# Pairing the cached-key score units at every second mix strip, with the matching key-load schedule on the sync queue

A Trainium2 kernel in raw Bass, reviewed for correctness before it was run.

## The reference

~~~python
import jax, jax.numpy as jnp
from jax import lax
import numpy as np
D_MODEL = 1024
BATCH = 1
SEQ = 256
DEPTH = 2
DEC_BATCH = 8
DEC_SEQ = 4
PAST_LEN = 1024
PAGE_SIZE = 128
HEAD_DIM = 64
DIL_PAIRS = ((128, 1), (512, 4), (2048, 16))
N_DIL = len(DIL_PAIRS)
H_A = D_MODEL // 2 // HEAD_DIM
H_B = D_MODEL // 2 // HEAD_DIM
H_BKV = 2
G_B = H_B // H_BKV
SWA_WINDOW = 128
H_R = 4
DK_R = D_MODEL // H_R
DV_R = 2 * DK_R
RET_CHUNK = 128
D_FF = 4 * D_MODEL
ROPE_THETA = 10000.0
BLOCK = 128
NORM_EPS = 1e-6
GN_EPS = 1e-5
NEG_INF = -1e30
N_EVEN = (DEPTH + 1) // 2
N_ODD = DEPTH // 2
A_COLS = N_DIL * 3 * H_A * HEAD_DIM
B_Q = H_B * HEAD_DIM
B_KV = H_BKV * HEAD_DIM
MIX_IN = A_COLS + B_Q + 2 * B_KV
MIX_OUT = (H_A + H_B) * HEAD_DIM
RET_QK = H_R * DK_R
RET_V = H_R * DV_R
RET_IN = 2 * RET_QK + 2 * RET_V
kernel_name = 'hybrid_dilated_swa_retention_decoder_step'
def _rmsnorm(x, g):
    xf = x.astype(jnp.float32)
    y = xf * lax.rsqrt(jnp.mean(xf * xf, axis=-1, keepdims=True) + NORM_EPS)
    return (y * g.astype(jnp.float32)).astype(x.dtype)
def _rope(x, pos):
    dh = x.shape[-1]
    half = dh // 2
    inv = ROPE_THETA ** (-jnp.arange(half, dtype=jnp.float32) * (2.0 / dh))
    ang = jnp.asarray(pos, jnp.float32)[:, None] * inv[None, :]
    ang = ang.reshape((x.shape[1],) + (1,) * (x.ndim - 3) + (half,))
    c, s = jnp.cos(ang), jnp.sin(ang)
    xf = x.astype(jnp.float32)
    x1, x2 = xf[..., :half], xf[..., half:]
    return jnp.concatenate([x1 * c - x2 * s, x2 * c + x1 * s], axis=-1).astype(x.dtype)
def _attend(q, k, v, mask, sink=None):
    qf = q.astype(jnp.float32) * (q.shape[-1] ** -0.5)
    s = jnp.einsum('...qhgd,...khd->...hgqk', qf, k.astype(jnp.float32))
    s = jnp.where(mask, s, NEG_INF)
    m = jnp.max(s, axis=-1)
    if sink is not None:
        sk = sink.astype(jnp.float32)[:, :, None]
        m = jnp.maximum(m, sk)
    p = jnp.exp(s - m[..., None])
    l = jnp.sum(p, axis=-1)
    if sink is not None:
        l = l + jnp.exp(sk - m)
    o = jnp.einsum('...hgqk,...khd->...qhgd', p, v.astype(jnp.float32))
    l_q = jnp.moveaxis(l, -1, -3)
    o = o / l_q[..., None]
    lse = jnp.moveaxis(m, -1, -3) + jnp.log(l_q)
    return o.astype(q.dtype), lse
def _banded(q, k, v, window_back, sink=None):
    N, L, Hk, G, Dh = q.shape
    nb = -(-L // BLOCK)
    Lp = nb * BLOCK
    qb = jnp.pad(q, ((0, 0), (0, Lp - L), (0, 0), (0, 0), (0, 0))).reshape(N, nb, BLOCK, Hk, G, Dh)
    def blocks(x):
        xp = jnp.pad(x, ((0, 0), (BLOCK, Lp - L), (0, 0), (0, 0)))
        return jnp.concatenate([xp[:, :Lp].reshape(N, nb, BLOCK, Hk, Dh),
                                xp[:, BLOCK:].reshape(N, nb, BLOCK, Hk, Dh)], axis=2)
    kb, vb = blocks(k), blocks(v)
    blk = np.arange(nb)[:, None, None]
    i = np.arange(BLOCK)[None, :, None]
    j = np.arange(2 * BLOCK)[None, None, :]
    diff = i + BLOCK - j
    mask = (diff >= 0) & (diff <= window_back) & (blk * BLOCK - BLOCK + j >= 0)
    mask = mask[None, :, None, None]
    o, lse = _attend(qb, kb, vb, mask, sink)
    return o.reshape(N, Lp, Hk, G, Dh)[:, :L], lse.reshape(N, Lp, Hk, G)[:, :L]
def _dilated_prompt(q, k, v, dil, span):
    N, S, H, Dh = q.shape
    Ls = S // dil
    def to_res(x):
        return x.reshape(N, Ls, dil, H, Dh).swapaxes(1, 2).reshape(N * dil, Ls, H, Dh)
    o, lse = _banded(to_res(q)[:, :, :, None], to_res(k), to_res(v), span)
    o = o[:, :, :, 0].reshape(N, dil, Ls, H, Dh).swapaxes(1, 2).reshape(N, S, H, Dh)
    lse = lse[:, :, :, 0].reshape(N, dil, Ls, H).swapaxes(1, 2).reshape(N, S, H)
    return o, lse
def _ab_project(h, w_in, pos):
    N, L, _ = h.shape
    z = h @ w_in
    za = z[..., :A_COLS].reshape(N, L, N_DIL, 3, H_A, HEAD_DIM)
    qa = _rope(za[:, :, :, 0], pos)
    ka = _rope(za[:, :, :, 1], pos)
    va = za[:, :, :, 2]
    zb = z[..., A_COLS:]
    qb = _rope(zb[..., :B_Q].reshape(N, L, H_BKV, G_B, HEAD_DIM), pos)
    kb = _rope(zb[..., B_Q:B_Q + B_KV].reshape(N, L, H_BKV, HEAD_DIM), pos)
    vb = zb[..., B_Q + B_KV:].reshape(N, L, H_BKV, HEAD_DIM)
    return qa, ka, va, qb, kb, vb
def _ab_merge(oa_list, lse_list, ob, w_out):
    lse = jnp.stack(lse_list, axis=2)
    wts = jax.nn.softmax(lse, axis=2)
    oa = jnp.sum(wts[..., None] * jnp.stack(oa_list, axis=2).astype(jnp.float32), axis=2).astype(ob.dtype)
    N, L = oa.shape[:2]
    y = jnp.concatenate([oa.reshape(N, L, H_A * HEAD_DIM), ob.reshape(N, L, H_B * HEAD_DIM)], axis=-1)
    return y @ w_out
def _ab_prompt(h, pos, w_in, w_out, sinks):
    S = h.shape[1]
    qa, ka, va, qb, kb, vb = _ab_project(h, w_in, pos)
    oa_list, lse_list, rows = [], [], []
    for g, (win, dil) in enumerate(DIL_PAIRS):
        o, lse = _dilated_prompt(qa[:, :, g], ka[:, :, g], va[:, :, g], dil, win // dil)
        oa_list.append(o)
        lse_list.append(lse)
        wb = min(win, S)
        rows.append(jnp.stack([ka[:, S - wb:, g], va[:, S - wb:, g]], axis=2))
    ob, _ = _banded(qb, kb, vb, SWA_WINDOW - 1, sinks.reshape(H_BKV, G_B))
    wb = min(SWA_WINDOW, S)
    swa_rows = jnp.stack([kb[:, S - wb:], vb[:, S - wb:]], axis=2)
    return _ab_merge(oa_list, lse_list, ob, w_out), rows, swa_rows
def _ab_sample(h, pos, dil_caches, cache_swa, w_in, w_out, sinks):
    T = h.shape[1]
    qa, ka, va, qb, kb, vb = _ab_project(h, w_in, pos)
    oa_list, lse_list, rows = [], [], []
    for g, (win, dil) in enumerate(DIL_PAIRS):
        cache = dil_caches[g]
        wb = cache.shape[1]
        m = np.arange(win // dil + 1)
        idx = wb + np.arange(T)[:, None] - dil * m[None, :]
        from_new = idx >= wb
        valid = idx >= 0
        kv_new = jnp.stack([ka[:, :, g], va[:, :, g]], axis=2)
        g_cache = cache[:, np.clip(idx, 0, wb - 1)]
        g_new = kv_new[:, np.clip(idx - wb, 0, T - 1)]
        kv = jnp.where(from_new[None, :, :, None, None, None], g_new, g_cache)
        mask = valid.reshape(1, T, 1, 1, 1, -1)
        o, lse = _attend(qa[:, :, g][:, :, None, :, None, :], kv[:, :, :, 0], kv[:, :, :, 1], mask)
        oa_list.append(o[:, :, 0, :, 0])
        lse_list.append(lse[:, :, 0, :, 0])
        rows.append(kv_new)
    wb = cache_swa.shape[1]
    kc = jnp.concatenate([cache_swa[:, :, 0], kb], axis=1)
    vc = jnp.concatenate([cache_swa[:, :, 1], vb], axis=1)
    kpos = PAST_LEN - wb + np.arange(wb + T)
    diff = np.asarray(pos)[:, None] - kpos[None, :]
    mask = ((diff >= 0) & (diff <= SWA_WINDOW - 1))[None, None, None]
    ob, _ = _attend(qb, kc, vc, mask, sinks.reshape(H_BKV, G_B))
    swa_rows = jnp.stack([kb, vb], axis=2)
    return _ab_merge(oa_list, lse_list, ob, w_out), rows, swa_rows
def _retention(q, k, v, state):
    N, L, H, Dk = q.shape
    Dv = v.shape[-1]
    C = RET_CHUNK if L % RET_CHUNK == 0 else L
    nc = L // C
    log_g = jnp.log(1.0 - 2.0 ** (-5.0 - jnp.arange(H, dtype=jnp.float32)))
    ii = jnp.arange(C, dtype=jnp.float32)
    diff = ii[:, None] - ii[None, :]
    decay = jnp.where(diff >= 0, jnp.exp(jnp.maximum(diff, 0.0)[None] * log_g[:, None, None]), 0.0)
    q_dec = jnp.exp((ii + 1.0)[:, None] * log_g[None, :])
    k_dec = jnp.exp((C - 1.0 - ii)[:, None] * log_g[None, :])
    c_dec = jnp.exp(C * log_g)
    def to_chunks(x):
        return x.astype(jnp.float32).reshape(N, nc, C, H, x.shape[-1]).swapaxes(0, 1)
    def step(S, xs):
        qc, kc, vc = xs
        a = jnp.einsum('nihd,njhd->nhij', qc, kc) * decay[None]
        o = (jnp.einsum('nhij,njhe->nihe', a, vc)
             + jnp.einsum('nihd,nhde->nihe', qc * q_dec[None, :, :, None], S))
        S = c_dec[None, :, None, None] * S + jnp.einsum('njhd,njhe->nhde', kc * k_dec[None, :, :, None], vc)
        return S, o
    S, o = lax.scan(step, state.astype(jnp.float32), (to_chunks(q), to_chunks(k), to_chunks(v)))
    return o.swapaxes(0, 1).reshape(N, L, H, Dv), S
def _ret_mixer(h, pos, state, w_in, w_out):
    N, L, _ = h.shape
    z = h @ w_in
    q = _rope(z[..., :RET_QK].reshape(N, L, H_R, DK_R), pos)
    k = _rope(z[..., RET_QK:2 * RET_QK].reshape(N, L, H_R, DK_R), pos) * (DK_R ** -0.5)
    v = z[..., 2 * RET_QK:2 * RET_QK + RET_V].reshape(N, L, H_R, DV_R)
    gate = z[..., 2 * RET_QK + RET_V:]
    o, S = _retention(q, k, v, state)
    mu = jnp.mean(o, axis=-1, keepdims=True)
    var = jnp.mean(jnp.square(o - mu), axis=-1, keepdims=True)
    o = (o - mu) * lax.rsqrt(var + GN_EPS)
    y = (jax.nn.silu(gate.astype(jnp.float32)) * o.reshape(N, L, RET_V)).astype(h.dtype)
    return y @ w_out, S
def _mlp(h, w1, w2):
    a = jax.nn.relu(h @ w1)
    return (a * a) @ w2
def setup_inputs(seed: int = 0) -> dict:
    key = jax.random.key(seed)
    ks = jax.random.split(key, 15)
    def nrm(k, shape, scale):
        return jax.random.normal(k, shape, jnp.float32) * scale
    return {
        'x_prompt': nrm(ks[0], (BATCH, SEQ, D_MODEL), 1.0),
        'x_sample': nrm(ks[1], (DEC_BATCH, DEC_SEQ, D_MODEL), 1.0),
        'cache_dil_w128': nrm(ks[2], (N_EVEN, DEC_BATCH, min(DIL_PAIRS[0][0], PAST_LEN), 2, H_A, HEAD_DIM), 1.0),
        'cache_dil_w512': nrm(ks[3], (N_EVEN, DEC_BATCH, min(DIL_PAIRS[1][0], PAST_LEN), 2, H_A, HEAD_DIM), 1.0),
        'cache_dil_w2048': nrm(ks[4], (N_EVEN, DEC_BATCH, min(DIL_PAIRS[2][0], PAST_LEN), 2, H_A, HEAD_DIM), 1.0),
        'cache_swa': nrm(ks[5], (N_EVEN, DEC_BATCH, min(SWA_WINDOW, PAST_LEN), 2, H_BKV, HEAD_DIM), 1.0),
        'state_ret': nrm(ks[6], (N_ODD, DEC_BATCH, H_R, DK_R, DV_R), 0.5),
        'norm_gains': 1.0 + nrm(ks[7], (DEPTH, 4, D_MODEL), 0.05),
        'w_in_mix': nrm(ks[8], (N_EVEN, D_MODEL, MIX_IN), D_MODEL ** -0.5),
        'w_out_mix': nrm(ks[9], (N_EVEN, MIX_OUT, D_MODEL), MIX_OUT ** -0.5),
        'attn_sinks': nrm(ks[10], (N_EVEN, H_B), 1.0),
        'w_in_ret': nrm(ks[11], (N_ODD, D_MODEL, RET_IN), D_MODEL ** -0.5),
        'w_out_ret': nrm(ks[12], (N_ODD, RET_V, D_MODEL), RET_V ** -0.5),
        'w_ff1': nrm(ks[13], (DEPTH, D_MODEL, D_FF), D_MODEL ** -0.5),
        'w_ff2': nrm(ks[14], (DEPTH, D_FF, D_MODEL), D_FF ** -0.5),
    }
def reference(x_prompt, x_sample, cache_dil_w128, cache_dil_w512, cache_dil_w2048, cache_swa, state_ret,
              norm_gains, w_in_mix, w_out_mix, attn_sinks, w_in_ret, w_out_ret, w_ff1, w_ff2):
    xp, xs = x_prompt, x_sample
    dil_caches = (cache_dil_w128, cache_dil_w512, cache_dil_w2048)
    dil_p = [[] for _ in DIL_PAIRS]
    dil_s = [[] for _ in DIL_PAIRS]
    swa_p, swa_s, ret_p, ret_s = [], [], [], []
    pos_p = np.arange(xp.shape[1])
    pos_s = PAST_LEN + np.arange(xs.shape[1])
    for layer in range(DEPTH):
        gn = norm_gains[layer]
        hp = _rmsnorm(xp, gn[0])
        hs = _rmsnorm(xs, gn[0])
        if layer % 2 == 0:
            e = layer // 2
            mp, rows_p, sw_p = _ab_prompt(hp, pos_p, w_in_mix[e], w_out_mix[e], attn_sinks[e])
            ms, rows_s, sw_s = _ab_sample(hs, pos_s, [c[e] for c in dil_caches], cache_swa[e],
                                          w_in_mix[e], w_out_mix[e], attn_sinks[e])
            for g in range(N_DIL):
                dil_p[g].append(rows_p[g])
                dil_s[g].append(rows_s[g])
            swa_p.append(sw_p)
            swa_s.append(sw_s)
        else:
            o = layer // 2
            zero_state = jnp.zeros((xp.shape[0], H_R, DK_R, DV_R), jnp.float32)
            mp, st_p = _ret_mixer(hp, pos_p, zero_state, w_in_ret[o], w_out_ret[o])
            ms, st_s = _ret_mixer(hs, pos_s, state_ret[o], w_in_ret[o], w_out_ret[o])
            ret_p.append(st_p.astype(state_ret.dtype))
            ret_s.append(st_s.astype(state_ret.dtype))
        xp = xp + _rmsnorm(mp, gn[1])
        xs = xs + _rmsnorm(ms, gn[1])
        xp = xp + _rmsnorm(_mlp(_rmsnorm(xp, gn[2]), w_ff1[layer], w_ff2[layer]), gn[3])
        xs = xs + _rmsnorm(_mlp(_rmsnorm(xs, gn[2]), w_ff1[layer], w_ff2[layer]), gn[3])
    return (xp, xs,
            jnp.stack(dil_p[0]), jnp.stack(dil_s[0]),
            jnp.stack(dil_p[1]), jnp.stack(dil_s[1]),
            jnp.stack(dil_p[2]), jnp.stack(dil_s[2]),
            jnp.stack(swa_p), jnp.stack(swa_s),
            jnp.stack(ret_p), jnp.stack(ret_s))
_drawn_inputs = setup_inputs
def setup_inputs(seed=0):
    import zlib
    import numpy as np
    out = dict(_drawn_inputs(seed))
    spreads = {}
    factors = {}
    for name, (base, spread) in spreads.items():
        noise = np.random.default_rng([zlib.crc32(name.encode()), seed]).standard_normal(out[name].shape)
        drawn = base * np.exp(spread * noise) if base else spread * noise
        out[name] = __import__('jax').numpy.asarray(drawn.astype(out[name].dtype))
    for name, factor in factors.items():
        out[name] = (out[name] * factor).astype(out[name].dtype)
    return out
~~~

## The kernel before

This version passed the check below.

Parts that the change does not touch are left out, as marked.

~~~python
from contextlib import ExitStack
import numpy as np
import concourse.bass as bass
from concourse import mybir
F32 = mybir.dt.float32
F32R = mybir.dt.float32r
ALU = mybir.AluOpType
ACT = mybir.ActivationFunctionType
ds = bass.ds
P = 128
D = 1024
KT = D // P
SEQ = 256
NB, NT = 8, 4
NS = NB * NT
T = SEQ + NS
PAST = 1024
HD = 64
HALF = HD // 2
NH = 8
NG = 3
DILS = (1, 4, 16)
WINS = (128, 512, 2048)
NBR = NG + 1
NHR, DK, DV = 4, 256, 512
DFF = 4 * D
SC = 256
RAWS = 4
SPL = 2
HALF_STRIP = KT * SC // 2
GBUF = 2
ROW_PAD = 4
EPS = 1e-6
GN_EPS = 1e-5
NEG = -1e30
SCALE = HD ** -0.5
NKT = 8
CD = (NKT - 1) * P
CW = NKT * P
CB = ((1, 0, 512), (2, 512, 256), (0, 768, P), (3, CD, P))
CLOAD = 1024
CL = 4
NG_D = NB // 4
SROW = CW + P
CPART = 512
KSLOTS = 2
N_CUNIT = 16
N_Q, N_KV, N_BKV, N_MIXOUT, N_FF, N_RETIN, N_RETOUT = 8, 12, 1, 4, 16, 24, 8
S_Q = 0
S_KV = S_Q + N_Q
S_BKV = S_KV + N_KV
S_MIXOUT = S_BKV + N_BKV
S_FF1A = S_MIXOUT + N_MIXOUT
S_FF2A = S_FF1A + N_FF
S_RETIN = S_FF2A + N_FF
S_RETOUT = S_RETIN + N_RETIN
S_FF1B = S_RETOUT + N_RETOUT
S_FF2B = S_FF1B + N_FF
N_STRIPS = S_FF2B + N_FF
Q_ORDER = (1, 2, 0, 3)
MIX_ORDER = (2, 3, 4, 5, 0, 1, 6, 7, 20, 8, 9, 12, 13, 16, 17, 10, 11, 14, 15, 18, 19)
P_BKV, P_K, P_V = 8, 9, 15
USER = tuple(range(10)) + (11,) + tuple(range(13, 23))
K_AT = tuple(range(3, 15)) + (18, 18, 19, 19)
C_AT = 7 * (8, 9) + (1, 2) + (3, 8, 9, 0, 5, 7, 1, 2, 4, 6, 3, 8, 9, 0, 4, 6)
V_STEP = ((), (1, 2), (3, 4), (5, 6, 7), (), (9, 10, 11), (12, 13, 14), (15,), ())
V_PART = (NKT - 1,) + tuple(range(NKT - 1))
def _head_strips(h):
    return 4 + h, h, 8 + 2 * h, 9 + 2 * h
RET_ORDER = (_head_strips(0) + _head_strips(1) + (16, 17) + _head_strips(2) + (18, 19) + _head_strips(3)
             + (20, 21, 22, 23))
P_V_END = (3, 7, 13, 19)
HEAD_AT = (4, 9, 14, 20)
GATE_AT = (10, 16, 22)
RET_RAW = 4
U_AT = (4, 4, 7, 11, 11, 12, 13, 16, 16, 17, 18, 21, 21, 22, 23, 25)
U_SLOTS = 3
OUT_ORDER = (0, 1, 4, 6, 2, 3, 5, 7)
OUT_BANK = (0, 2, 6, 4)
POST_NORM = ((0, 1), (0, 3), (1, 1), (1, 3))
X_GROUPS = ((0, 1), (1, 1), (2, 2), (4, 2), (6, 2))
X_LAST = ((0, 2), (2, 2), (4, 2), (6, 2))
N_RUN = (10, 13)
N_RUN_FIRST = 14
N_RUN_ROWS = 4
N_RUN_OUT = 11
HALF_COUNT = (1, 3, 4, 6)
C_GAIN = 0
C_SINKP = C_GAIN + 64
C_SINKD = C_SINKP + 16
C_KDEC = C_SINKD + 4
C_EPS = C_KDEC + 8
C_GNEPS = C_EPS + 1
C_HEAD = C_GNEPS + 1
N_COL = C_HEAD + 4
GAMMA = [1.0 - 2.0 ** (-5.0 - h) for h in range(NHR)]
def build_program(nc, wst, x_in, cols, trig, mats, pmask, dmask, rmask, qkdec, kcache, vcache, state,
                  x_out, k_out, v_out, pstate_out, sstate_out):
    with ExitStack() as ctx:
        def sem(name):
            return ctx.enter_context(nc.semaphore(name))
        def sb(name, shape, dt=F32, scope=ctx):
            return scope.enter_context(nc.sbuf_tensor(name, shape, dt))
        raw = sb("raw", [P, RAWS, KT * SC])
        with ExitStack() as held:
            w_area = sb("w_area", [P, 2 * SPL, KT * SC], F32, held)
        wH = sb("wH", [P, SPL, KT * SC], F32R)
        wL = sb("wL", [P, SPL, KT * SC], F32R)
        x = sb("x", [P, KT, T])
        hH_rows = sb("hH", [P, KT, T + ROW_PAD], F32R)
        hL_rows = sb("hL", [P, KT, T + ROW_PAD], F32R)
        hH, hL = hH_rows[:, :, 0:T], hL_rows[:, :, 0:T]
        y = sb("y", [P, KT, T])
        sqacc = sb("sqacc", [P, 4, T])
        sq, acc = sqacc[:, 0:2, :], sqacc[:, 2:4, :]
        norms = sb("norms", [P, 4, T])
        sumsq, rms, rs_post, rs_pre = (norms[:, i, :] for i in range(4))
        tmp = sb("tmp", [P, 2, T])
        tok = sb("tok", [P, 6])
        trigs = sb("trigs", [P, 4, T])
        trig_sb, trigR = trigs[:, 0:2, :], trigs[:, 2:4, :]
        col = sb("col", [P, N_COL])
        scratch = sb("scratch", [P, 1])
        mat = sb("mat", [P, 7, P])
        NVT = 4 * NG + 1
        with ExitStack() as mix:
            qT = sb("qT", [P, 4 * NBR, T], F32, mix)
            kT = sb("kT", [P, 4 * NBR, T], F32, mix)
            vtok = sb("vtok", [P, 2, NVT * P], F32, mix)
            vnew = tmp[:, :, :].rearrange("p a t -> p (a t)")[:, 0:NH * HD]
            pm = sb("pm", [P, NBR, 2 * P], F32, mix)
            dm = sb("dm", [P, CW], F32, mix)
            dm_new = trig_sb[:, 0, 0:NG_D * P]
            cache_sb = sb("cache_sb", [P, KSLOTS, 4 * CPART], F32, mix)
            vT = sb("vT", [P, NVT, T], F32, mix)
            small = sb("small", [P, 4, 10], F32, mix)
            ob_sb = dm[:, :].rearrange("p (g c) -> p g c", g=NG_D)
            dsm = tmp[:, :, :].rearrange("p a t -> p (a t)")[:, 512:512 + 20 * NG_D].rearrange("p (g c) -> p g c", g=NG_D)
            nt_sb = acc.rearrange("p a t -> p (a t)")[:, 0:NG_D * P]
            sp_sb = y[:, :, :].rearrange("p k t -> p (k t)").rearrange("p (g c) -> p g c", g=NG_D)
            st_sb = sp_sb
            kz = y[:, 0, :]
            vT_flat = vT[:, :, :].rearrange("p a t -> p (a t)")
            PW = 9 * P
            p_bufs = [vT_flat[:, 0:PW], vT_flat[:, PW:2 * PW], sqacc[:, :, :].rearrange("p a t -> p (a t)"),
                      norms[:, :, :].rearrange("p a t -> p (a t)")]
            pt_bufs = [a.rearrange("p (b c) -> p b c", b=3)
                       for a in (vT_flat[:, 2 * PW:3 * PW], trigs[:, :, :].rearrange("p a t -> p (a t)"))]
            vtok_flat = vtok[:, :, :].rearrange("p a t -> p (a t)")
            def qz(br, s):
                i = 2 * br + s
                at = (vtok_flat[:, 512 * i:512 * i + 512] if i < 6
                      else (tmp if i == 6 else norms[:, 0:2, :]).rearrange("p a t -> p (a t)")[:, 0:512])
                return at.rearrange("p (z c) -> p z c", z=2)
            def cslot(n):
                i = C_AT[n]
                at = raw[:, i, :] if i < 4 else w_area[:, i - 4, :] if i < 8 else cache_sb[:, i - 8, :]
                return at.rearrange("p (q c) -> p q c", q=4)
        with ExitStack() as ffs:
            aH = sb("aH", [P, 4 * KT, T], F32R, ffs)
            aL = sb("aL", [P, 4 * KT, T], F32R, ffs)
            relu_sb = sb("relu_sb", [P, 2, 2, T], F32, ffs)
            a_sb = sb("a_sb", [P, 2, T], F32, ffs)
        with ExitStack() as ret:
            with ExitStack() as r1:
                vTr = sb("vTr", [P, 4 * NHR, T], F32, r1)
                gate = sb("gate", [P, 4 * NHR, T], F32, r1)
            with ExitStack() as r2:
                yH = sb("yH", [P, 4 * NHR, T], F32R, r2)
                yL = sb("yL", [P, 4 * NHR, T], F32R, r2)
                qr = sb("qr", [P, 4, T], F32, r2)
                kr = sb("kr", [P, 4, T], F32, r2)
                sslot = sb("sslot", [P, 2, 4 * DV], F32, r2)
                vtok_r = sb("vtok_r", [P, 2, DV], F32, r2)
                ktok_r = sb("ktok_r", [P, 2, DK], F32, r2)
                vpad = sb("vpad", [P, 4, 8, NS], F32, r2)
                kpad = sb("kpad", [P, 2, 8, NS], F32, r2)
                rm = sb("rm", [P, NHR, T], F32, r2)
                kst = sb("kst", [P, 2, DK], F32R, r2)
                vst = sb("vst", [P, 2, DV], F32R, r2)
                ps_sb = sb("ps_sb", [P, 2, DV], F32, r2)
            vtok_s = mat[0:NS, 3:7, :].rearrange("p a c -> p (a c)")
            os_sb = ps_sb[:, 0, :]
            trig_flat = trig_sb[:, :, :].rearrange("p a t -> p (a t)")
            at_sb = trig_flat[:, 0:13 * NS]
            dec_q = trig_flat[:, 13 * NS:17 * NS].rearrange("p (h c) -> p h c", h=NHR)
            kd = sumsq[:, 0:2 * NS].rearrange("p (z c) -> p z c", z=2)
            dec_k = sumsq[:, 2 * NS:6 * NS].rearrange("p (h c) -> p h c", h=NHR)
            qpad = tmp
            own_q = tmp[:, :, 0:2 * 132].rearrange("p z (g r) -> p z g r", g=2)[:, :, :, 0:P].rearrange(
                "p z g (q c) -> p z g q c", q=4)[:, :, :, :, 0:NT]
            o_sb = y[:, 0:4, :]
            oc_sb = y[:, 4:8, :]
            def unit(u):
                at = sslot[:, u % U_SLOTS, :] if u % U_SLOTS < 2 else raw[:, 0, :]
                return at.rearrange("p (n e) -> p n e", n=4)
        banks = ctx.enter_context(nc.psum_tensor("banks", [P, 8, 512], F32))
        def G(j):
            return banks[:, 2 * (j % 2):2 * (j % 2) + 2, 0:T]
        def pair(u):
            return banks[:, 2 * u:2 * u + 2, 0:T]
        def mix_bank(j):
            return pair(j) if j in (2, 3) else G(j)
        def both(a):
            return a.unsqueeze(1).broadcast_to([P, 2, T])
        ident, mean_d, mean_v = mat[:, 0, :], mat[:, 1, :], mat[:, 2, :]
        MS = banks[:, 7, 0:T]
        MSC, TOKENS = banks[:, 7, 0:3], (0, P, T - P)
        eps, gn_eps = col[:, C_EPS:C_EPS + 1], col[:, C_GNEPS:C_GNEPS + 1]
        S26 = banks[:, 2:7, :].rearrange("p a c -> p (a c)")
        def late(u):
            if u >= NH:
                return banks[:, 2 + u % 2, 0:256]
            return S26[:, 0:768] if u % 2 == 0 else S26[:, 1792:2560]
        def early(u):
            if u >= NH:
                return banks[:, 2 + u % 2, 256:384]
            return S26[:, 768:1152] if u % 2 == 0 else S26[:, 1408:1792]
        def rounds(u):
            return 3 * (u + 1) if u < NH else 3 * NH + u - NH + 1
        def o_bank(p):
            return banks[:, 4, P:P + SEQ]
        def out_y(j):
            return banks[:, OUT_BANK[j]:OUT_BANK[j] + 2, 0:T]
        def raw_slot(at):
            p = at - S_RETIN
            return 1 + (p - RET_RAW) % 3 if RET_RAW <= p < N_RETIN else at % RAWS
        def own_head(g, hp, e):
            r = slice(64 * e, 64 * e + 64)
            src = banks[r, 5:7, hp * P:hp * P + P].rearrange("p m (n s t h) -> p m n s t h", n=4, s=2, t=NT)
            return (lambda dst: dst[r, :, SEQ + 16 * g:SEQ + 16 * g + 16].rearrange(
                        "p (m k) (n t) -> p m k n t", m=2, t=NT)[:, :, hp, :, :],
                    src[:, :, :, hp // 2, :, 2 * (hp % 2) + e])
        def gain(layer, norm, k):
            c = C_GAIN + (4 * layer + norm) * KT + k
            return col[:, c:c + 1]
        cols_in, mats_in, x_landed, trig_in, mask_in, rmask_in = map(
            sem, ("cols_in", "mats_in", "x_landed", "trig_in", "mask_in", "rmask_in"))
        w_landed = [sem(f"w_landed{i}") for i in range(RAWS)]
        h_round, l_split, strip_used = map(sem, ("h_round", "l_split", "strip_used"))
        g_dve, y_copied, g_act = map(sem, ("g_dve", "y_copied", "g_act"))
        hx_round, hx_split = map(sem, ("hx_round", "hx_split"))
        sq_sum, ms_done, rms_done, rs_done = map(sem, ("sq_sum", "ms_done", "rms_done", "rs_done"))
        t_done, x_done = map(sem, ("t_done", "x_done"))
        rope_mul, rope_out, trigR_done, kz_done, sel_done = map(
            sem, ("rope_mul", "rope_out", "trigR_done", "kz_done", "sel_done"))
        v_turned, v_tok, k_stored, v_stored = map(sem, ("v_turned", "v_tok", "k_stored", "v_stored"))
        scored, masked, max_scaled, negmax, exp_done, l_done, p_norm, p_turned, pt_copied, pv_done = map(sem, (
            "scored", "masked", "max_scaled", "negmax", "exp_done", "l_done", "p_norm", "p_turned", "pt_copied",
            "pv_done"))
        o_round, o_split, q_zero, q_spread = map(sem, ("o_round", "o_split", "q_zero", "q_spread"))
        c_landed = [sem(f"c_landed{i}") for i in range(10)]
        pick_round, pick_split = sem("pick_round"), sem("pick_split")
        c_used, v_new, d_newmasked, v_stored2 = map(sem, ("c_used", "v_new", "d_newmasked", "v_stored2"))
        d_newT, d_newcopied, d_newrow, d_masked, d_max, d_max2, d_negmax, d_exp, d_l, d_norm, d_pturned, d_ptcopied = map(
            sem, ("d_newT", "d_newcopied", "d_newrow", "d_masked", "d_max", "d_max2", "d_negmax", "d_exp", "d_l",
                  "d_norm", "d_pturned", "d_ptcopied"))
        d_ocopA, d_ocopB, d_oturned = map(sem, ("d_ocopA", "d_ocopB", "d_oturned"))
        relu_sq, a_round, a_split = map(sem, ("relu_sq", "a_round", "a_split"))
        fin = sem("fin")
        half_round, half_split = sem("half_round"), sem("half_split")
        half_landed, x_landed2, x0_sum, xsq0 = map(sem, ("half_landed", "x_landed2", "x0_sum", "xsq0"))
        mix_round, mix_split = sem("mix_round"), sem("mix_split")
        d_valcopied = sem("d_valcopied")
        low_split = sem("low_split")
        on_diagonal, rs_spread = sem("on_diagonal"), sem("rs_spread")
        half_used, sq_half, xsq2, x_sum = map(sem, ("half_used", "sq_half", "xsq2", "x_sum"))
        gated, sqrt_loaded = sem("gated"), sem("sqrt_loaded")
        s_landed = [sem(f"s_landed{i}") for i in range(U_SLOTS)]
        s_stored = [sem(f"s_stored{i}") for i in range(U_SLOTS)]
        rw_landed = [sem(f"rw_landed{i}") for i in range(3)]
        o_paired, o_summed, o_added, centred = map(sem, ("o_paired", "o_summed", "o_added", "centred"))
        r_dec, r_zero, r_padH, r_padL, r_turned, r_tok, r_pturned, r_stack = map(
            sem, ("r_dec", "r_zero", "r_padH", "r_padL", "r_turned", "r_tok", "r_pturned", "r_stack"))
        os_copied, os_turned, o_copied = map(sem, ("os_copied", "os_turned", "o_copied"))
        r_scored, r_decayed, r_state, r_scopied, r_out, r_sread, r_outer, r_updated = map(
            sem, ("r_scored", "r_decayed", "r_state", "r_scopied", "r_out", "r_sread", "r_outer", "r_updated"))
        y_gated, gn_mean, gn_sq, gn_rms, gn_rs, yr_round, yr_split, ps_stored = map(
            sem, ("y_gated", "gn_mean", "gn_sq", "gn_rms", "gn_rs", "yr_round", "yr_split", "ps_stored"))
        block = ctx.enter_context(nc.Block())
        RET_GROUP = {4: 0, 5: 1, 6: 2, 7: 3}
        def landed(at):
            p = at - S_RETIN
            if RET_RAW <= p < N_RETIN:
                return rw_landed[(p - RET_RAW) % 3], (p - RET_RAW) // 3 + 1
            return w_landed[at % RAWS], at // RAWS + 1 - (0 if p < RET_RAW else (N_RETIN - RET_RAW) // RAWS)
        NU = 2 * NH
        GD_FF1A, GD_RET, GD_FF1B = 23, 39, 63
        def loop(eng, first, count, body, peel=0):
            assert count % RAWS == 0
            for i in range(peel):
                for u in range(RAWS):
                    body(RAWS * i + first + u, u, i)
            if peel < count // RAWS:
                with eng.Fori(peel, count // RAWS) as i:
                    for u in range(RAWS):
                        body(RAWS * i + (first + u), u, i)
        @block.sync
        def _(sp):
            sp.dma_start(col[:, :], cols).then_inc(cols_in, 16)
            for c, arrived, k, arrived2 in ((slice(0, HALF_STRIP), half_landed, slice(0, KT // 2), x_landed),
                                            (slice(HALF_STRIP, KT * SC), w_landed[0], slice(KT // 2, KT), x_landed2)):
                sp.dma_start(raw[:, 0, c], wst[MIX_ORDER[0]][:, c]).then_inc(arrived, 16)
                sp.dma_start(x[:, k, :], x_in[:, k, :]).then_inc(arrived2, 16)
            sp.dma_start(raw[:, 1, :], wst[MIX_ORDER[1]]).then_inc(w_landed[1], 16)
            sp.dma_start(mat[:, :, :], mats).then_inc(mats_in, 16)
            for s in range(2, RAWS):
                sp.dma_start(raw[:, s, :], wst[MIX_ORDER[s]]).then_inc(w_landed[s], 16)
            sp.dma_start(trig_sb[:, :, :], trig[0]).then_inc(trig_in, 16)
            def strip(s, slot):
                sp.wait_ge(l_split, s - RAWS + 1)
                sp.dma_start(raw[:, slot, :], wst[ds(s, 1)].rearrange("a p n -> (a p) n")).then_inc(w_landed[slot], 16)
            def key_load(k):
                hf, g, j = k // 8, k // CL % NG_D, k % CL
                sp.dma_start(cslot(k), kcache[4 * g:4 * g + 4, j, :, CPART * hf:CPART * hf + CPART].rearrange("n p k -> p n k")
                             ).then_inc(c_landed[C_AT[k]], 16)
            def value_load(k):
                g, i = k // 8, V_PART[k % 8]
                sp.dma_start(cslot(N_CUNIT + k),
                             vcache[4 * g:4 * g + 4, i // 2, :, CPART * (i % 2):CPART * (i % 2) + CPART].rearrange(
                                 "n p k -> p n k")).then_inc(c_landed[C_AT[N_CUNIT + k]], 16)
            def strips(first, end):
                whole = (end - first) // RAWS * RAWS
                if whole:
                    loop(sp, first, whole, lambda s, u, i: strip(s, (first + u) % RAWS))
                for s in range(first + whole, end):
                    strip(s, s % RAWS)
            for k in range(KSLOTS):
                key_load(k)
            for s in range(RAWS, S_MIXOUT):
                sp.wait_ge(l_split, s - RAWS + 1)
                sp.dma_start(raw[:, s % RAWS, :], wst[MIX_ORDER[s]]).then_inc(w_landed[s % RAWS], 16)
                if s == RAWS:
                    sp.dma_start(dm[:, :], dmask[:, 0:CW]).then_inc(mask_in, 16)
                if s == RAWS + 1:
                    sp.wait_ge(trigR_done, 1)
                    sp.dma_start(dm_new[:, :], dmask[:, CW:CW + NG_D * P]).then_inc(mask_in, 16)
                if s == RAWS + 2:
                    sp.dma_start(pm[:, :, :], pmask).then_inc(mask_in, 16)
                if K_AT[0] + 5 <= s <= K_AT[11] + 5:
                    sp.wait_ge(c_used, s - 6 - KSLOTS + 1)
                    key_load(s - 6)
            for s in (17, 18):
                sp.wait_ge(l_split, s + 1)
                key_load(s - 3)
            sp.wait_ge(l_split, 20)
            value_load(0)
            for k in (1, 2):
                sp.wait_ge(c_used, 12 + k)
                value_load(k)
            sp.wait_ge(l_split, 21)
            value_load(3)
            sp.wait_ge(strip_used, S_MIXOUT - 1)
            value_load(4)
            value_load(5)
            for k in (6, 7):
                sp.wait_ge(c_used, 9 + k)
                value_load(k)
            sp.wait_ge(strip_used, S_MIXOUT)
            value_load(8)
            value_load(9)
            for k in range(10, 14):
                sp.wait_ge(c_used, N_CUNIT + k - 9)
                value_load(k)
            for s, after in ((S_MIXOUT, 6), (S_MIXOUT + 1, 7)):
                sp.wait_ge(c_used, N_CUNIT + after + 1)
                strip(s, s % RAWS)
            for k, after in ((14, 8), (15, 9)):
                sp.wait_ge(c_used, N_CUNIT + after + 1)
                value_load(k)
            for s, after in ((S_MIXOUT + 2, 10), (S_MIXOUT + 3, 13)):
                sp.wait_ge(c_used, N_CUNIT + after + 1)
                strip(s, s % RAWS)
            strips(S_MIXOUT + N_MIXOUT, S_RETIN)
            for s in range(S_RETIN, S_RETIN + RET_RAW):
                sp.wait_ge(l_split, s - RAWS + 1)
                sp.dma_start(raw[:, s % RAWS, :], wst[S_RETIN + RET_ORDER[s - S_RETIN]]).then_inc(w_landed[s % RAWS], 16)
            sp.wait_ge(strip_used, S_RETIN)
            sp.dma_start(trig_sb[:, :, :], trig[1]).then_inc(trig_in, 16)
            sp.dma_start(rm[:, :, :], rmask).then_inc(rmask_in, 16)
            def unit_load(u):
                h, g, z = u // 4, u // 2 % 2, u % 2
                if u == 2:
                    sp.wait_ge(l_split, S_RETIN + RET_RAW)
                if u >= U_SLOTS:
                    sp.wait_ge(s_stored[u % U_SLOTS], 16 * (u // U_SLOTS))
                sp.dma_start(unit(u), state[4 * g:4 * g + 4, h, z * P:z * P + P, :].rearrange("n p e -> p n e")
                             ).then_inc(s_landed[u % U_SLOTS], 16)
            for p in range(RET_RAW, N_RETIN + N_RETOUT):
                for u in range(4 * NHR):
                    if U_AT[u] == p:
                        unit_load(u)
                s = S_RETIN + p
                if p < N_RETIN:
                    sp.wait_ge(l_split, s - (3 if p >= RET_RAW + 3 else RAWS) + 1)
                    sp.dma_start(raw[:, raw_slot(s), :], wst[S_RETIN + RET_ORDER[p]]).then_inc(rw_landed[(p - RET_RAW) % 3], 16)
                else:
                    sp.wait_ge(l_split, s - (1 if p < N_RETIN + 2 else RAWS) + (0 if p < N_RETIN + 2 else 1))
                    if p == N_RETIN + 3:
                        sp.wait_ge(s_stored[2], 16 * 5)
                    sp.dma_start(raw[:, raw_slot(s), :], wst[S_RETOUT + OUT_ORDER[p - N_RETIN]]).then_inc(w_landed[s % RAWS], 16)
                if p == RET_RAW + 1:
                    sp.wait_ge(trigR_done, 2)
                    sp.dma_start(dec_q[:, :, :], qkdec[:, 0]).then_inc(rmask_in, 16)
                    sp.dma_start(dec_k[:, :, :], qkdec[:, 1]).then_inc(rmask_in, 16)
            strips(S_RETOUT + N_RETOUT, N_STRIPS)
            for k, n in X_LAST:
                sp.wait_ge(x_done, 3 * KT + k + n)
                sp.dma_start(x_out[:, k:k + n, :], x[:, k:k + n, :]).then_inc(fin, 16)
            sp.wait_ge(fin, 16 * len(X_LAST))
        @block.gpsimd
        def _(pool):
            pool.wait_ge(rs_done, 1)
            pool.wait_ge(a_split, 1)
            for at in (vtok_flat[:, 0:6 * 512], qz(3, 0), qz(3, 1)):
                nc.gpsimd.memset(at, 0.0).then_inc(q_zero, 1)
            pool.wait_ge(q_zero, 3)
            for i, br in enumerate(Q_ORDER):
                pool.wait_ge(rope_out, 1 + 2 * (2 * i + 2))
                for s in range(2):
                    for h in range(4):
                        r = slice(32 * h, 32 * h + 32)
                        nc.gpsimd.tensor_copy(
                            qz(br, s)[r].rearrange("p z (n s t h) -> p z n s t h", n=NB, s=2, t=NT)[:, :, :, s, :, h],
                            qT[r, 4 * br + 2 * s:4 * br + 2 * s + 2, SEQ:T].rearrange(
                                "p z (n t) -> p z n t", t=NT)).then_inc(q_spread, 1)
            pool.wait_ge(g_dve, GBUF + USER[18] + 1)
            pool.dma_start(v_out[:, 0:8, :], vT[:, 0:8, :]).then_inc(v_stored, 16)
            pool.wait_ge(g_dve, GBUF + USER[20] + 1)
            pool.dma_start(v_out[:, 8:NVT, :], vT[:, 8:NVT, :]).then_inc(v_stored2, 16)
            pool.wait_ge(rope_out, 1 + 2 * 4 * NBR)
            pool.wait_ge(pv_done, NH)
            pool.dma_start(k_out, kT[:, :, :]).then_inc(k_stored, 16)
            pool.wait_ge(strip_used, S_RETIN)
            nc.gpsimd.memset(vpad[:, :, :, :], 0.0).then_inc(r_zero, 1)
            nc.gpsimd.memset(kpad[:, :, :, :], 0.0).then_inc(r_zero, 1)
            for h in range(NHR):
                for z in range(2):
                    pool.wait_ge(r_scopied, 2 * h + z + 1)
                    pool.dma_start(pstate_out[h, z * P:(z + 1) * P, :], ps_sb[:, z, :]).then_inc(ps_stored, 16)
                for u in range(4 * h, 4 * h + 4):
                    g, z = u // 2 % 2, u % 2
                    pool.wait_ge(r_updated, 2 * (u + 1))
                    pool.dma_start(sstate_out[4 * g:4 * g + 4, h, z * P:z * P + P, :].rearrange("n p e -> p n e"),
                                   unit(u)).then_inc(s_stored[u % U_SLOTS], 16)
            pool.wait_ge(k_stored, 16)
            pool.wait_ge(v_stored, 16)
            pool.wait_ge(v_stored2, 16)
            pool.wait_ge(ps_stored, 16 * 2 * NHR)
            for j in range(U_SLOTS):
                pool.wait_ge(s_stored[j], 16 * (6 if j == 0 else 5))
        @block.tensor
        def _(pe):
            def product(s, u, out, hi, lo, start=True, stop=True, half=False):
                pe.wait_ge(l_split, s + 1)
                for m in range(2):
                    for k in range(KT):
                        mm = tile_product(u, out, hi, lo, m, k, start, stop)
                        if half and (m, k) == (0, KT - 1):
                            mm.then_inc(half_used, 1)
                mm.then_inc(strip_used, 1)
            def tile_product(u, out, hi, lo, m, k, start=True, stop=True):
                c = slice(k * SC + m * P, k * SC + m * P + P)
                first, last = start and k == 0, stop and k == KT - 1
                nc.tensor.matmul(out[:, m, :], wH[:, u % 2, c], hi[:, k, :], start=first, stop=False)
                nc.tensor.matmul(out[:, m, :], wH[:, u % 2, c], lo[:, k, :], start=False, stop=False)
                return nc.tensor.matmul(out[:, m, :], wL[:, u % 2, c], hi[:, k, :], start=False, stop=last)
            def run(n):
                for _ in range(n):
                    nc.tensor.matmul(banks[:, 2, 0:T], wL[:, S_MIXOUT % 2, 0:P], wL[:, S_MIXOUT % 2, 0:T], start=True, stop=True)
            def mean_square(which, of, ready, count):
                pe.wait_ge(ready, count)
                nc.tensor.matmul(MS, which, of, start=True, stop=True).then_inc(ms_done, 1)
            def first_product(out):
                pe.wait_ge(cols_in, 16)
                for _ in range(N_RUN_FIRST):
                    nc.tensor.matmul(banks[0:64, 6, 0:N_COL], col[:, 0:64], col[:, 0:N_COL], start=True, stop=True)
                pe.wait_ge(half_split, 1)
                for k in range(KT):
                    if k == KT // 2:
                        pe.wait_ge(l_split, 1)
                    pe.wait_ge(hx_split, k + 1)
                    for m in range(2):
                        mm = tile_product(0, out, hH, hL, m, k)
                mm.then_inc(strip_used, 1)
            def second_product(out):
                pe.wait_ge(l_split, 2)
                for m in range(2):
                    for k in range(KT):
                        mm = tile_product(1, out, hH, hL, m, k)
                        if (m, k) == (0, 6):
                            pe.wait_ge(mats_in, 16)
                            mean_square(mean_d, sumsq[:, :], x0_sum, 3)
                mm.then_inc(strip_used, 1)
            def post_mean(e):
                pe.wait_ge(sq_sum, 4 * e + 4)
                for t, at in enumerate(TOKENS):
                    nc.tensor.matmul(MSC[:, t:t + 1], acc[:, 0, at:at + P], mean_d[:, 0:1], start=t == 0, stop=False,
                                     skip_group_check=True)
                pe.wait_ge(g_act, 4 * e + 4)
                for t, at in enumerate(TOKENS):
                    mm = nc.tensor.matmul(MSC[:, t:t + 1], sq[:, 1, at:at + P], mean_d[:, 0:1], start=False, stop=t == 2,
                                          skip_group_check=True)
                mm.then_inc(ms_done, 1)
            def spread_root(e):
                pe.wait_ge(on_diagonal, 3 * (e + 1))
                nc.tensor.matmul(MS, mean_d, rs_post[:, :], start=True, stop=True).then_inc(rs_spread, 1)
# ... lines 508 to 568 left out
            def cached_scores(k):
# ... lines 570 to 576 left out
                for br, k0, kn in CB:
                    if k0 // CPART != hf:
                        continue
                    for q in range(4):
                        mm = nc.tensor.matmul(
# ... lines 582 to 584 left out
                            start=j == 0 and k0 % CPART == 0, stop=j == CL - 1, skip_group_check=True)
                mm.then_inc(c_used, 1)
            def new_scores():
                pe.wait_ge(rope_out, 1 + 2 * 4 * NBR)
# ... lines 589 to 614 left out
            for p in range(S_MIXOUT):
# ... lines 616 to 621 left out
                if p in (P_K, P_K + 1):
                    spread_keys(p - P_K)
                for k, at in enumerate(K_AT):
                    if at == p:
                        if k == 12:
# ... lines 627 to 708 left out
            def window_values(g):
# ... lines 710 to 713 left out
                for q in range(4):
                    mm = nc.tensor.matmul(out[32 * q:32 * q + 32, :], st_sb[:, g, CD + 32 * q:CD + 32 * q + 32],
                                          cslot(N_CUNIT + k)[:, q, :].rearrange("p (k f d) -> p k f d", k=2, f=4)[:, :, 0, :],
                                          start=False, stop=True, skip_group_check=True)
                mm.then_inc(c_used, 1)
            def new_values(g):
                nc.tensor.matmul(banks[:, 7, :], st_sb[0:96, g, CW:SROW], vnew[0:96, :], start=True, stop=False,
                                 skip_group_check=True)
            def cached_values(k):
                g, i, n = k // 8, V_PART[k % 8], N_CUNIT + k
                pe.wait_ge(c_landed[C_AT[n]], 16 * (C_AT[:n].count(C_AT[n]) + 1))
                for q in range(4):
                    mm = nc.tensor.matmul(banks[32 * q:32 * q + 32, 7, :], st_sb[:, g, i * P + 32 * q:i * P + 32 * q + 32],
                                          cslot(n)[:, q, :], start=False, stop=i == NKT - 2, skip_group_check=True)
                mm.then_inc(c_used, 1)
            def turn_o(g):
                pe.wait_ge(d_ocopA, g + 1)
# ... lines 731 to 1009 left out
        def _(act):
# ... lines 1011 to 1159 left out
            def round_mix(half):
                if half == 0:
                    arrived, loads = landed(S_MIXOUT)
                    act.wait_ge(arrived, 16 * loads)
                    act.wait_ge(c_used, N_CUNIT + 6)
                c = slice(half * HALF_STRIP, half * HALF_STRIP + HALF_STRIP)
                nc.scalar.activation(wH[:, S_MIXOUT % 2, c], raw[:, S_MIXOUT % RAWS, c],
# ... lines 1167 to 1170 left out
            def copy_o_samples(g):
                act.wait_ge(c_used, N_CUNIT + 8 * (g + 1))
                nc.scalar.activation(sp_sb[:, g, 0:512], banks[:, 7, :], ACT.Copy).then_inc(d_ocopA, 1)
            def pick_act(g, pairs):
# ... lines 1175 to 1179 left out
            for p in range(NH + 1):
# ... lines 1181 to 1204 left out
                if p == 0:
                    copy_st(1)
            act.wait_ge(c_used, N_CUNIT + 16)
            round_strip(S_MIXOUT + 1, S_MIXOUT + 1)
            for j in range(N_MIXOUT):
# ... lines 1210 to 1332 left out
        def _(dve):
# ... lines 1334 to 1490 left out
            def old_masks(g):
                dve.wait_ge(c_used, 12 if g == 0 else N_CUNIT)
                old = banks[:, 4 + 2 * g:6 + 2 * g, :].rearrange("p a c -> p (a c)")
                for a, (c, w) in enumerate(((slice(0, CD), slice(0, CD)), (slice(CD + 96, SROW - NS), slice(CD, CW)))):
# ... lines 1495 to 1594 left out
            def copy_o_samples(g):
                dve.wait_ge(c_used, N_CUNIT + 8 * g + 1)
                nc.vector.tensor_copy(
                    ob_sb[:, g, :].rearrange("p (k f d) -> p k f d", k=2, f=4),
# ... lines 1599 to 1832 left out
def _positions():
    return np.concatenate([np.arange(SEQ), np.tile(PAST + np.arange(NT), NB)])
# ... lines 1835 to 1899 left out
def kernel(x_prompt, x_sample, cache_dil_w128, cache_dil_w512, cache_dil_w2048, cache_swa, state_ret,
# ... lines 1901 to 1922 left out
    args = [nc.dram_tensor(n, a.shape, mybir.dt.from_np(a.dtype), kind="ExternalInput").ap() for n, a in ins.items()]
    args += [nc.dram_tensor(n, s, F32, kind="ExternalOutput").ap() for n, s in outs.items()]
# ... lines 1925 to 1940 left out
~~~

## The change

The cached-key score units of the sample attention were spread one per mix strip. The change runs them two at a time after every second strip, so that both key slots are consumed together and PE switches less often between projection products and cache products. On the sync queue the refill of a key slot is now derived from `K_AT` itself. Unit `k` is issued five strips after the place where unit `k - KSLOTS` is scored, once `c_used` shows that unit done.

~~~diff
--- before.py
+++ after.py
@@ -60,9 +60,9 @@
 Q_ORDER = (1, 2, 0, 3)
 MIX_ORDER = (2, 3, 4, 5, 0, 1, 6, 7, 20, 8, 9, 12, 13, 16, 17, 10, 11, 14, 15, 18, 19)
 P_BKV, P_K, P_V = 8, 9, 15
 USER = tuple(range(10)) + (11,) + tuple(range(13, 23))
-K_AT = tuple(range(3, 15)) + (18, 18, 19, 19)
+K_AT = (4, 4, 6, 6, 8, 8, 10, 10, 12, 12, 14, 14, 18, 18, 19, 19)
 C_AT = 7 * (8, 9) + (1, 2) + (3, 8, 9, 0, 5, 7, 1, 2, 4, 6, 3, 8, 9, 0, 4, 6)
 V_STEP = ((), (1, 2), (3, 4), (5, 6, 7), (), (9, 10, 11), (12, 13, 14), (15,), ())
 V_PART = (NKT - 1,) + tuple(range(NKT - 1))
 def _head_strips(h):
@@ -336,11 +336,12 @@
                     sp.wait_ge(trigR_done, 1)
                     sp.dma_start(dm_new[:, :], dmask[:, CW:CW + NG_D * P]).then_inc(mask_in, 16)
                 if s == RAWS + 2:
                     sp.dma_start(pm[:, :, :], pmask).then_inc(mask_in, 16)
-                if K_AT[0] + 5 <= s <= K_AT[11] + 5:
-                    sp.wait_ge(c_used, s - 6 - KSLOTS + 1)
-                    key_load(s - 6)
+                for k in range(KSLOTS, 12):
+                    if K_AT[k - KSLOTS] + 5 == s:
+                        sp.wait_ge(c_used, k - KSLOTS + 1)
+                        key_load(k)
             for s in (17, 18):
                 sp.wait_ge(l_split, s + 1)
                 key_load(s - 3)
             sp.wait_ge(l_split, 20)
~~~

## The check

The check is the build for the chip, then a run in the instruction-level simulator with its race detector on. The run must end, and the outputs must be finite and agree with the reference within bounds. The ways it can end:

A. it passes
B. a data race: two accesses to the same memory (SBUF, PSUM or DRAM) that nothing orders, a PSUM bank conflict among them
C. a semaphore race: a wait that different increments can meet, or an increment or clear that is not ordered with a wait and can change what the wait sees
D. deadlock or hang: instructions wait on each other for ever, whether the build finds the cycle, the simulator stops, or the run times out
E. NaN or inf turns up in an output or on the way
F. wrong values: finite, but they differ from the reference by more than the check allows
G. a read of memory that was never written or still holds another tile's data, or an access out of bounds
H. the build refuses the kernel: no space, an operand or instruction that the hardware rules do not allow, or a check of the builder such as low-precision accumulation
I. the chip stops the program with an error

## The review, before the run

**Key loads against score units (highest risk).** `N_CUNIT = 16` units are scored, and each needs one `key_load`. `C_AT = 7 * (8, 9) + (1, 2) + ...` puts units 0 to 13 alternately on slots 8 and 9, and units 14 and 15 on raw slots 1 and 2.

Old schedule:
- Units 0 and 1 were loaded up front.
- In the strip loop, `K_AT[0] + 5 <= s <= K_AT[11] + 5` covered s = 8 to 19 with `key_load(s - 6)`, which is units 2 to 13.
- `for s in (17, 18)` loaded units 14 and 15 through `key_load(s - 3)`.
- The total was 16.

New schedule, from `for k in range(KSLOTS, 12)` and `K_AT[k - KSLOTS] + 5 == s`:
- s = 9: units 2, 3.
- s = 11: units 4, 5.
- s = 13: units 6, 7.
- s = 15: units 8, 9.
- s = 17: units 10, 11.
- s = 19 would match k = 12 and 13, since `K_AT[10]` and `K_AT[11]` are both 14, but the range stops at 11.
- The following loop still loads only 14 and 15, so the total is 14.

No other call makes up for units 12 and 13. `key_load` is local to the sync block, which is shown whole. The old code used 11 as an index of the unit being *scored* (`K_AT[11]`), while the new bound 12 applies to the unit being *loaded*, which is two further on. The bound needed is 14.

**What PE does.** `cached_scores(12)` runs at p = 18. Its wait is among the omitted lines. If it mirrors `cached_values`, it is `16 * (C_AT[:n].count(C_AT[n]) + 1)`. For unit 12 that is 16 * (6 + 1) = 112 on `c_landed[8]`. Units 0, 2, 4, 6, 8 and 10 give 6 * 16 = 96. Unit 13 likewise needs 112 on `c_landed[9]`, which also stands at 96.

**Whether anything else raises the count.** The next load on slot 8 is `value_load(1)` (`C_AT[17] = 8`). It sits behind `sp.wait_ge(c_used, 12 + k)`, so `c_used >= 13`. Each score unit increments `c_used` once, so 13 requires unit 12 to be finished. PE waits for slot 8 to land, and SP waits for PE to finish unit 12. That is a closed cycle. ACT and DVE then stall, and the block never ends.

**Why not stale data.** If unit 12 had no wait on its own landing, it would score unit 10's keys and give wrong values. Slot reuse with a cumulative count makes that unlikely.

**Checked and found safe.**
- Slot reuse for units 2 to 11: `sp.wait_ge(c_used, k - KSLOTS + 1)` orders each load after the previous user of the same slot.
- SP stall at s = 9: strip 9 is issued before the waits on `c_used` 1 and 2. PE reaches both units after p = 4 using strips already queued, so this adds no earlier cycle.
- Order of units on PE: the `K_AT` scan still issues k ascending, so `start=j == 0` and `stop=j == CL - 1` keep their order within each PSUM group.
- Odd units keep their old positions and even ones move one strip later. Nothing is scored before its query branch is ready, and units 8 and up move only from p = 11 to p = 12.
- Units 14 and 15 still wait for `l_split` 18 and 19 before overwriting raw slots 1 and 2.
- Shapes, dtypes, PSUM layout and numerics are untouched. The build has no new operand form to refuse.

**Least trusted place:** `for k in range(KSLOTS, 12)`.

Chances: A 2%, B 1%, C 1%, D 92%, E 0.5%, F 2%, G 1%, H 0.5%, I 0%.

Forecast: D.

## The result

The version deadlocked.

~~~text
DeadlockException: Deadlock detected!
simulate(): machine quiescent with 57 timeline(s) still parked — deadlock:
  core 0 I-129: parked on SemWait { wait: SyncWait { sync_type: semaphore, id: 159, ant_name: Some("c_used"), wait_mode: sem_ge_imm, wait_value: Some(13), wait_reg: None }, receive_overhead_ns: 0 }
  core 0 I-1584: parked on DeviceAcquire { device: Engine { engine: PE, component: WAIT_STAGE }, role: OTHER, parts: DeviceParts { mask: 65535, mode: 0 } }
  core 0 I-1584: parked on SemWait { wait: SyncWait { sync_type: semaphore, id: 155, ant_name: Some("c_landed8"), wait_mode: sem_ge_imm, wait_value: Some(112), wait_reg: None }, receive_overhead_ns: 29 }
  core 0 I-1585: parked on DeviceAcquire { device: Engine { engine: PE, component: WAIT_STAGE }, role: OTHER, parts: DeviceParts { mask: 65535, mode: 0 } }
  core 0 I-1586: parked on DeviceAcquire { device: Engine { engine: PE, component: WAIT_STAGE }, role: OTHER, parts: DeviceParts { mask: 65535, mode: 0 } }
  core 0 I-1587: parked on DeviceAcquire { device: Engine { engine: PE, component: WAIT_STAGE }, role: OTHER, parts: DeviceParts { mask: 65535, mode: 0 } }
  core 0 I-1588: parked on DeviceAcquire { device: Engine { engine: PE, component: WAIT_STAGE }, role: OTHER, parts: DeviceParts { mask: 65535, mode: 0 } }
  core 0 I-1589: parked on DeviceAcquire { device: Engine { engine: PE, component: WAIT_STAGE }, role: OTHER, parts: DeviceParts { mask: 65535, mode: 0 } }
  core 0 I-1590: parked on DeviceAcquire { device: Engine { engine: PE, component: WAIT_STAGE }, role: OTHER, parts: DeviceParts { mask: 65535, mode: 0 } }
  core 0 I-1591: parked on DeviceAcquire { device: Engine { engine: PE, component: WAIT_STAGE }, role: OTHER, parts: DeviceParts { mask: 65535, mode: 0 } }
  core 0 I-1592: parked on DeviceAcquire { device: Engine { engine: PE, component: ISSUE_QUEUE }, role: OTHER, parts: DeviceParts { mask: 65535, mode: 0 } }
  core 0 I-419: parked on SemWait { wait: SyncWait { sync_type: semaphore, id: 113, ant_name: Some("g_dve"), wait_mode: sem_ge_imm, wait_value: Some(25), wait_reg: None }, receive_overhead_ns: 8 }
  core 0 I-6571: parked on SemWait { wait: SyncWait { sync_type: semaphore, id: 129, ant_name: Some("v_turned"), wait_mode: sem_ge_imm, wait_value: Some(1), wait_reg: None }, receive_overhead_ns: 8 }
  core 0 I-6573: parked on DeviceAcquire { device: Engine { engine: Activation, component: WAIT_STAGE }, role: OTHER, parts: DeviceParts { mask: 65535, mode: 0 } }
[cut]
~~~

## The repair

A later version passed the same check. Against the failing version:

~~~diff
--- before.py
+++ after.py
@@ -331,19 +331,19 @@
                 sp.wait_ge(l_split, s - RAWS + 1)
                 sp.dma_start(raw[:, s % RAWS, :], wst[MIX_ORDER[s]]).then_inc(w_landed[s % RAWS], 16)
                 if s == RAWS:
                     sp.dma_start(dm[:, :], dmask[:, 0:CW]).then_inc(mask_in, 16)
                 if s == RAWS + 1:
                     sp.wait_ge(trigR_done, 1)
                     sp.dma_start(dm_new[:, :], dmask[:, CW:CW + NG_D * P]).then_inc(mask_in, 16)
                 if s == RAWS + 2:
                     sp.dma_start(pm[:, :, :], pmask).then_inc(mask_in, 16)
-                for k in range(KSLOTS, 12):
+                for k in range(KSLOTS, 14):
                     if K_AT[k - KSLOTS] + 5 == s:
                         sp.wait_ge(c_used, k - KSLOTS + 1)
                         key_load(k)
             for s in (17, 18):
                 sp.wait_ge(l_split, s + 1)
                 key_load(s - 3)
             sp.wait_ge(l_split, 20)
             value_load(0)
             for k in (1, 2):
~~~

## Why

The fault is the loop bound in `for k in range(KSLOTS, 12):`. It leaves the cached-key units 12 and 13 without a load.

**The count of loads.** Sixteen score units run, and each needs one `key_load`. Before the change, units 0 and 1 were loaded up front. The range `K_AT[0] + 5 <= s <= K_AT[11] + 5` gave s = 8 to 19, and `key_load(s - 6)` loaded units 2 to 13. The loop `for s in (17, 18):` loaded 14 and 15 through `key_load(s - 3)`.

After the change, `K_AT[k - KSLOTS] + 5 == s` gives these loads:
- s = 9: units 2 and 3
- s = 11: units 4 and 5
- s = 13: units 6 and 7
- s = 15: units 8 and 9
- s = 17: units 10 and 11

At s = 19 it would give units 12 and 13, because `K_AT[10]` and `K_AT[11]` are both 14. The range stops at 11. Only 14 of the 16 units are loaded.

**Waiter and holder in code order.** On PE, unit 12 is scored at p = 18. `C_AT[12]` is 8, and six earlier entries of `C_AT` are also 8, so the unit needs the seventh landing on slot 8: 16 * 7 = 112. Units 0, 2, 4, 6, 8 and 10 give 96. The tool shows this wait: `c_landed8` with `wait_value: Some(112)`. The `c_used` increment of unit 12 follows that wait in PE's stream.

On the sync queue the order after the strip loop is the loads of units 14 and 15, the wait for `l_split` 20, `value_load(0)` on slot 3, and then `sp.wait_ge(c_used, 12 + k)` with k = 1. The tool shows that wait too: `c_used` with `wait_value: Some(13)`. Twelve score units have finished, so `c_used` stands at 12. The next load on slot 8 is `value_load(1)` (`C_AT[17]` is 8), directly behind this wait.

PE therefore waits for a load on slot 8, and the two left in the program, `value_load(1)` and `value_load(11)`, both stand behind a wait for PE's own unit 12. Neither can move. Removing the `c_used` wait would not have helped: `value_load(1)` would then have met the 112 with value data in place of keys.

The other parked waits fit a stall downstream. The `g_dve` value 25 is `GBUF + USER[20] + 1` = 2 + 22 + 1, the second `v_out` store on the Pool queue. The list is cut, so not every waiter can be placed.

**The repair.** One line changes, to `range(KSLOTS, 14)`. It adds the two loads at s = 19, which lies inside the loop because `S_MIXOUT` is 21. They wait for `c_used` 11 and 12, so units 10 and 11 are done with slots 8 and 9 before these are refilled. `c_landed8` then reaches 112 before `value_load(1)`. This is a cure: the missing data is moved, and no wait is loosened.

The paired `K_AT` stays as it was in the failing version, and that version passed with it. The pairing itself is therefore not at fault. Whether it gains time is not shown.

## On a chip

It would hang on a chip as well, because no instruction in the program can raise the semaphore for slot 8 to 112 before PE passes unit 12. This rests on the code and on the Trainium skill's page "Debugging Trainium Hangs", which names an unsatisfiable set of semaphore waits as a usual cause of a kernel hang; a run on hardware is not run.

## The review in hindsight

The forecast was right, and the cause was named to the line. The deciding step was to write out the loads strip by strip for the old and the new schedule and to compare the totals, 16 against 14. It then worked out the wait of unit 12 as 112 against 96 landed and found the next load on slot 8 behind `c_used >= 13`. The tool printed both waits, 112 and 13. The wait inside `cached_scores` was left out of the listing; the review took it from the matching line in `cached_values` and said so.

It also explained the slip in the bound: `K_AT[11]` indexed the unit being scored, while the new range counts the unit being loaded, which is `KSLOTS` further on.

One sentence is loose: "units 8 and up move only from p = 11 to p = 12" is true of unit 8 alone. Unit 9 stays at 12 and unit 10 moves from 13 to 14. Its neighbouring sentence, that odd units stay and even ones move one strip later, holds for units 0 to 11 (units 12 to 15 do not move), and the outcome does not depend on it.

## What to carry to other kernels

When a schedule of loads is rewritten from one index to another, list every load under the old and the new form and compare the totals with the number of consumers. A bound that counted the unit being consumed must grow by the number of slots when it counts the unit being loaded. Where one semaphore counts landings for a reused slot, a single missing load leaves the consumer short, and the next load on that slot may stand behind a wait for that very consumer.
